# A change to a kernel

A Trainium2 kernel in Tile. Each change is traced through the code before it is run; then its result is given, and at the end why.

## The reference

~~~python
import jax, jax.numpy as jnp
from jax import lax
import numpy as np
D_MODEL = 2048
BATCH = 1
SEQ = 512
DEPTH = 1
CHUNK = 64
N_MIXERS = 2
EPS = 1e-6
SSM_EXPAND = 2
D_INNER = SSM_EXPAND * D_MODEL
SSM_HEADDIM = 64
SSM_HEADS = D_INNER // SSM_HEADDIM
SSM_GROUPS = 8
SSM_HEADS_PER_GROUP = SSM_HEADS // SSM_GROUPS
SSM_STATE = 128
SSM_CONV = 4
SSD_CHUNK = CHUNK
CONV_DIM = D_INNER + 2 * SSM_GROUPS * SSM_STATE
SSM_IN = D_INNER + CONV_DIM + SSM_HEADS
DT_MIN = 1e-3
DT_MAX = 1e-1
POOL_EXPAND = 2
D_POOL = POOL_EXPAND * D_MODEL
POOL_WINDOWS = (2, 4, 8, 16)
POOL_GROUPS = len(POOL_WINDOWS)
POOL_GROUP_DIM = D_POOL // POOL_GROUPS
kernel_name = "hybrid_ssd_multiscale_pool_trunk"
def rmsnorm(x, g):
    xf = x.astype(jnp.float32)
    y = xf * lax.rsqrt(jnp.mean(xf * xf, axis=-1, keepdims=True) + EPS)
    return (y * g.astype(jnp.float32)).astype(x.dtype)
def causal_depthwise_conv(x, w, b):
    k_taps = w.shape[0]
    length = x.shape[1]
    xp = jnp.pad(x, ((0, 0), (k_taps - 1, 0), (0, 0)))
    y = b
    for k in range(k_taps):
        y = y + xp[:, k:k + length] * w[k]
    return y
def ssd_chunked_scan(xdt, a_dt, bm, cm):
    bsz, length, g, r, p = xdt.shape
    n = bm.shape[-1]
    n_chunks = length // SSD_CHUNK
    def to_chunks(t):
        t = t.reshape((bsz, n_chunks, SSD_CHUNK) + t.shape[2:])
        return jnp.moveaxis(t, 1, 0)
    mask = jnp.tril(jnp.ones((SSD_CHUNK, SSD_CHUNK), dtype=bool))[None, :, :, None, None]
    def step(state, inp):
        xc, ac, bc, cc = inp
        cs = jnp.cumsum(ac, axis=1)
        seg = cs[:, :, None] - cs[:, None, :]
        decay = jnp.exp(jnp.where(mask, seg, -jnp.inf))
        cb = jnp.einsum("blgn,bsgn->blsg", cc, bc)
        y_diag = jnp.einsum("blsg,blsgr,bsgrp->blgrp", cb, decay, xc)
        y_off = jnp.einsum("blgn,bgrpn,blgr->blgrp", cc, state, jnp.exp(cs))
        last = cs[:, -1]
        w_in = jnp.exp(last[:, None] - cs)
        new_state = state * jnp.exp(last)[..., None, None] + jnp.einsum(
            "bsgn,bsgr,bsgrp->bgrpn", bc, w_in, xc)
        return new_state, y_diag + y_off
    state0 = jnp.zeros((bsz, g, r, p, n), jnp.float32)
    _, ys = lax.scan(step, state0, (to_chunks(xdt), to_chunks(a_dt), to_chunks(bm), to_chunks(cm)))
    return jnp.moveaxis(ys, 0, 1).reshape(bsz, length, g, r, p)
def ssm_mixer(h, w_in, conv_w, conv_b, dt_bias, a_log, d_skip, norm_g, w_out):
    bsz, length, _ = h.shape
    g, r, p, n = SSM_GROUPS, SSM_HEADS_PER_GROUP, SSM_HEADDIM, SSM_STATE
    proj = h @ w_in
    z = proj[..., :D_INNER]
    xbc = proj[..., D_INNER:D_INNER + CONV_DIM]
    dt = proj[..., D_INNER + CONV_DIM:]
    xbc = jax.nn.silu(causal_depthwise_conv(xbc, conv_w, conv_b)).astype(jnp.float32)
    xs = xbc[..., :D_INNER].reshape(bsz, length, g, r, p)
    bm = xbc[..., D_INNER:D_INNER + g * n].reshape(bsz, length, g, n)
    cm = xbc[..., D_INNER + g * n:].reshape(bsz, length, g, n)
    dt = jax.nn.softplus(dt.astype(jnp.float32) + dt_bias.astype(jnp.float32))
    dt = dt.reshape(bsz, length, g, r)
    a = -jnp.exp(a_log.astype(jnp.float32)).reshape(g, r)
    y = ssd_chunked_scan(xs * dt[..., None], dt * a, bm, cm)
    y = y + d_skip.astype(jnp.float32).reshape(g, r, 1) * xs
    y = y.reshape(bsz, length, D_INNER) * jax.nn.silu(z.astype(jnp.float32))
    y = rmsnorm(y, norm_g)
    return y.astype(h.dtype) @ w_out
def pool_mixer(h, w_in, w_group, scale, w_out):
    bsz, length, _ = h.shape
    proj = h @ w_in
    u = proj[..., :D_POOL].astype(jnp.float32).reshape(bsz, length, POOL_GROUPS, POOL_GROUP_DIM)
    gate = proj[..., D_POOL:].astype(jnp.float32)
    cs = jnp.cumsum(u, axis=1)
    pos = jnp.arange(1, length + 1, dtype=jnp.int32)
    means = []
    for gi, win in enumerate(POOL_WINDOWS):
        c = cs[:, :, gi]
        shifted = jnp.pad(c, ((0, 0), (win, 0), (0, 0)))[:, :length]
        cnt = jnp.minimum(pos, win).astype(jnp.float32)[None, :, None]
        means.append((c - shifted) / cnt)
    mixed = jnp.stack(means, axis=2) - u
    mixed = jnp.einsum("blgc,gcd->blgd", mixed, w_group.astype(jnp.float32))
    mixed = mixed.reshape(bsz, length, D_POOL) * scale.astype(jnp.float32)
    y = mixed * jax.nn.silu(gate)
    return y.astype(h.dtype) @ w_out
def setup_inputs(seed: int = 0) -> dict:
    key = jax.random.key(seed)
    ks = jax.random.split(key, 20)
    n_a = (DEPTH + N_MIXERS - 1) // N_MIXERS
    n_b = DEPTH // N_MIXERS
    f32 = jnp.float32
    x = jax.random.normal(ks[0], (BATCH, SEQ, D_MODEL), f32)
    ln_g = 1.0 + 0.05 * jax.random.normal(ks[1], (DEPTH, D_MODEL), f32)
    final_g = 1.0 + 0.05 * jax.random.normal(ks[2], (D_MODEL,), f32)
    ssm_w_in = jax.random.normal(ks[3], (n_a, D_MODEL, SSM_IN), f32) * D_MODEL ** -0.5
    ssm_conv_w = jax.random.normal(ks[4], (n_a, SSM_CONV, CONV_DIM), f32) * SSM_CONV ** -0.5
    ssm_conv_b = 0.01 * jax.random.normal(ks[5], (n_a, CONV_DIM), f32)
    u_dt = jax.random.uniform(ks[6], (n_a, SSM_HEADS), f32)
    dt0 = jnp.exp(u_dt * (np.log(DT_MAX) - np.log(DT_MIN)) + np.log(DT_MIN))
    ssm_dt_bias = dt0 + jnp.log(-jnp.expm1(-dt0))
    ssm_a_log = jnp.log(jax.random.uniform(ks[7], (n_a, SSM_HEADS), f32, 1.0, 16.0))
    ssm_d = 1.0 + 0.1 * jax.random.normal(ks[8], (n_a, SSM_HEADS), f32)
    ssm_norm_g = 1.0 + 0.05 * jax.random.normal(ks[9], (n_a, D_INNER), f32)
    ssm_w_out = jax.random.normal(ks[10], (n_a, D_INNER, D_MODEL), f32) * D_INNER ** -0.5
    pool_w_in = jax.random.normal(ks[11], (n_b, D_MODEL, 2 * D_POOL), f32) * D_MODEL ** -0.5
    pool_w_group = jax.random.normal(ks[12], (n_b, POOL_GROUPS, POOL_GROUP_DIM, POOL_GROUP_DIM), f32) * POOL_GROUP_DIM ** -0.5
    pool_scale = 1.0 + 0.1 * jax.random.normal(ks[13], (n_b, D_POOL), f32)
    pool_w_out = jax.random.normal(ks[14], (n_b, D_POOL, D_MODEL), f32) * D_POOL ** -0.5
    return {"x": x, "ln_g": ln_g, "final_g": final_g,
            "ssm_w_in": ssm_w_in, "ssm_conv_w": ssm_conv_w, "ssm_conv_b": ssm_conv_b,
            "ssm_dt_bias": ssm_dt_bias, "ssm_a_log": ssm_a_log, "ssm_d": ssm_d,
            "ssm_norm_g": ssm_norm_g, "ssm_w_out": ssm_w_out,
            "pool_w_in": pool_w_in, "pool_w_group": pool_w_group,
            "pool_scale": pool_scale, "pool_w_out": pool_w_out}
def reference(x, ln_g, final_g, ssm_w_in, ssm_conv_w, ssm_conv_b, ssm_dt_bias, ssm_a_log,
              ssm_d, ssm_norm_g, ssm_w_out, pool_w_in, pool_w_group, pool_scale, pool_w_out):
    for i in range(DEPTH):
        j = i // N_MIXERS
        hn = rmsnorm(x, ln_g[i])
        if i % N_MIXERS == 0:
            x = x + ssm_mixer(hn, ssm_w_in[j], ssm_conv_w[j], ssm_conv_b[j], ssm_dt_bias[j],
                              ssm_a_log[j], ssm_d[j], ssm_norm_g[j], ssm_w_out[j])
        else:
            x = x + pool_mixer(hn, pool_w_in[j], pool_w_group[j], pool_scale[j], pool_w_out[j])
    return rmsnorm(x, final_g)
_drawn_inputs = setup_inputs
def setup_inputs(seed=0):
    import zlib
    import numpy as np
    out = dict(_drawn_inputs(seed))
    spreads = {}
    factors = {'ssm_conv_b': 5.767}
    for name, (base, spread) in spreads.items():
        noise = np.random.default_rng([zlib.crc32(name.encode()), seed]).standard_normal(out[name].shape)
        drawn = base * np.exp(spread * noise) if base else spread * noise
        out[name] = __import__('jax').numpy.asarray(drawn.astype(out[name].dtype))
    for name, factor in factors.items():
        out[name] = (out[name] * factor).astype(out[name].dtype)
    return out
~~~

## The kernel

This version passes the check below. Parts that the changes do not touch are left out, as marked.

~~~python
from contextlib import ExitStack
import numpy as np
import concourse.bass as bass
import concourse.tile as tile
from concourse import mybir
from concourse._compat import with_exitstack
from concourse.masks import make_identity
F32 = mybir.dt.float32
F32R = mybir.dt.float32r
AF = mybir.ActivationFunctionType
ALU = mybir.AluOpType
MANUAL = {mybir.EngineType.PE, mybir.EngineType.SP, mybir.EngineType.Pool}
P = 128
L = 512
DM = 2048
KT = DM // P
DI = 4096
G = 8
H = 64
HD = 64
NC = L // P
UPG = 4
NU = G * UPG
EPS = 1e-6
KH = KT // 2
LH = L // 2
@with_exitstack
def mamba_layer(ctx: ExitStack, tc: tile.TileContext, d: dict, out: bass.AP):
    nc = tc.nc
    V, S, T, Q = nc.vector, nc.scalar, nc.tensor, nc.gpsimd
    sl = slice(None)
    ctx.enter_context(tc.manual_schedule(engines=MANUAL))
    urgent = tc.high_priority
    const = ctx.enter_context(tc.tile_pool(name="const", bufs=1))
    wp = ctx.enter_context(tc.tile_pool(name="wp", bufs=3))
    dram = ctx.enter_context(tc.tile_pool(name="dram", bufs=1, space=bass.MemoryType.DRAM))
    def psum(name, bufs):
        return tc.tile_pool(name=name, bufs=bufs, space=bass.MemoryType.PSUM)
    ps_mm = ctx.enter_context(psum("ps_mm", 2))
    ph1 = ExitStack()
    sp = ph1.enter_context(tc.tile_pool(name="ssd", bufs=1))
    phx = ExitStack()
    xp = phx.enter_context(tc.tile_pool(name="xhat", bufs=1, side="right"))
# ... lines 44 to 48 left out
    lng = const.tile([P, KT], F32, name="lng")
    S.dma_start(lng, d["lng"])
    one = const.tile([P, 1], F32, name="one")
    V.memset(one, 1.0)
    S.activation(one, one, AF.Identity)
    par = const.tile([P, 48 * 5 + 2 * NU], F32, name="par")
# ... lines 55 to 57 left out
    ng = par[:, 240 + NU:240 + 2 * NU]
    dab = const.tile([P, 2 * H], F32, name="dab")
    dtb, expa = dab[:, 0:H], dab[:, H:2 * H]
    RB = {"ra": 3, "rb": 1, "rc": 2}
    def load_piece(src, shape, name="ra"):
        raw = wp.tile(shape, F32, name=name, bufs=RB[name])
        nc.sync.dma_start(raw, src)
        return raw
    def split_piece(raw, shape, pool, names=("hi", "lo"), bufs=None):
        hi = pool.tile(shape, F32R, name=names[0], bufs=bufs)
        lo = pool.tile(shape, F32R, name=names[1], bufs=bufs)
        S.copy(out=hi, in_=raw)
        V.tensor_tensor(out=lo, in0=raw, in1=hi, op=ALU.subtract)
        return hi, lo
    def rsqrt_small(dst, ssq, pool, n, width, tag, bufs=1):
        v = pool.tile([P, width], F32, name=f"{tag}_v", bufs=bufs)
        V.tensor_scalar(out=v, in0=ssq, scalar1=1.0 / n, scalar2=EPS, op0=ALU.mult, op1=ALU.add)
# ... lines 75 to 78 left out
        V.tensor_tensor(out=t, in0=r, in1=r, op=ALU.mult)
        V.tensor_tensor(out=t, in0=t, in1=v, op=ALU.mult)
        V.tensor_scalar(out=t, in0=t, scalar1=-0.5, scalar2=1.5, op0=ALU.mult, op1=ALU.add)
        V.tensor_tensor(out=dst, in0=r, in1=t, op=ALU.mult)
    yscr = [dram.tile([P, UPG, L], F32, name=f"yscr{g}") for g in range(G)]
    cscr = dram.tile([H, L], F32, name="cscr")
    escr = dram.tile([H, 2 * P], F32, name="escr")
    NPL = 8
    seq = [(("B", 0), ("C", 0))]
    for u in range(NU):
        if u % UPG == 2 and u + 2 < NU:
            seq.append((("B", u // UPG + 1), ("C", u // UPG + 1)))
        seq.append((("x", u), ("z", u)))
    plain = [s for pair in (seq[0], seq[1], seq[2], seq[3]) for s in pair]
    quads = seq[NPL // 2:]
    tile_of = {"z": 0, "x": 32, "B": 64, "C": 72}
    QS = 28
    at = {s: i * KT for i, s in enumerate(plain)}
    for i, pair in enumerate(quads):
        for s in pair:
            at[s] = NPL * KT + i * QS
# ... lines 100 to 107 stand in the diff
    opieces = {}
    rtag = ("ra", "ra", "rb", "rc")
    def w_half(s, half):
        kind, i = s
        return d["wi"][tile_of[kind] + i, :, half * 8:half * 8 + 8, :]
    def get_piece(n):
        if n < 2 * NPL and n not in pieces:
# ... lines 115 to 121 stand in the diff
    xr = sp.tile([P, L + 3], F32, name="xr")
    def load_x(k2):
        raw = xp.tile([P, 2, L], F32, name=f"s{k2}")
        n = 2 if k2 else 1
        for j in range(0, 2, n):
            nc.sync.dma_start(raw[:, j:j + n, :], d["xT"][:, 2 * k2 + j:2 * k2 + j + n, :])
        return raw
    def split_x(k2, raw):
        for j in range(2):
            k = 2 * k2 + j
            S.activation(xh[:, k, :], raw[:, j, :], AF.Identity, scale=lng[:, k:k + 1])
            V.scalar_tensor_tensor(out=xl[:, k, :], in0=raw[:, j, :], scalar=lng[:, k:k + 1],
                                   in1=xh[:, k, :].bitcast(F32), op0=ALU.mult, op1=ALU.subtract)
    sx = const.tile([P, L], F32, name="sx")
    ssq = const.tile([P, 2 * NC], F32, name="ssq")
    def square_x(i):
        raw = xp.tile([P, DM // 2], F32, name=f"s{8 + i % 4}")
        nc.sync.dma_start(raw, d["x"][i // 2 * P:(i // 2 + 1) * P, (i % 2) * (DM // 2):(i % 2 + 1) * (DM // 2)])
        S.activation(raw, raw, AF.Square, accum_out=ssq[:, i:i + 1])
    def mm_k(ps, w, k8, k):
        hi, lo = w
        T.matmul(ps, hi[:, k8, :], xh[:, k, :], start=k == 0, stop=False)
        T.matmul(ps, hi[:, k8, :], xl[:, k, :], start=False, stop=False)
        T.matmul(ps, lo[:, k8, :], xh[:, k, :], start=False, stop=k == KT - 1)
    ps_bc = [ps_yo.tile([P, L], F32, name="yo"), ps_yd.tile([P, L], F32, name="yd")]
    w0, raws, xraw, dts = {}, {}, {}, {}
    def bc_raw(t, half):
        raws[t, half] = wp.tile(WSH, F32, name=rtag[2 * half + t], bufs=RB[rtag[2 * half + t]])
        names, bufs = (("h1h", "h1l"), 1) if t and half else (("hi", "lo"), None)
        w0[t, half] = [wp.tile(WSH, F32R, name=n, bufs=bufs) for n in names]
    def bc_load(t, half, c):
        nc.sync.dma_start(raws[t, half][:, c, :], w_half(plain[t], half)[:, c, :])
    def bc_split(t, half, c):
        raw, (hi, lo) = raws[t, half], w0[t, half]
        S.copy(out=hi[:, c, :], in_=raw[:, c, :])
        V.tensor_tensor(out=lo[:, c, :], in0=raw[:, c, :], in1=hi[:, c, :], op=ALU.subtract)
    q0, q1 = slice(0, 4), slice(4, 8)
    for t in range(2):
        bc_raw(t, 0)
    bc_load(0, 0, q0)
    xraw[0] = load_x(0)
    bc_load(1, 0, q0)
    xraw[1] = load_x(1)
    bc_load(0, 0, q1)
    bc_load(1, 0, q1)
    xraw[2] = load_x(2)
    for k in range(KT):
        if k == 0:
            bc_split(0, 0, q0)
            split_x(0, xraw[0])
            bc_split(1, 0, q0)
        elif k % 2 == 0:
# ... lines 174 to 176 left out
        if k == 2:
            for t in range(2):
                bc_split(t, 0, q1)
# ... lines 180 to 187 left out
        if k == 6:
            for t in range(2):
                bc_split(t, 1, q0)
            xraw[6] = load_x(6)
            xraw[7] = load_x(7)
        if k == 8:
            for t in range(2):
                bc_split(t, 1, q1)
        if k == 10:
            nc.sync.dma_start(par, d["par"])
            get_piece(4)
            wd = xp.tile([P, KT, HD], F32, name="s0")
# ... lines 200 to 205 left out
    ident = const.tile([P, P], F32, name="ident")
    make_identity(nc, ident)
    mask = const.tile([P, 3, P], F32, name="mask")
    Q.memset(mask, 1.0)
    for i in (0, 1):
        Q.affine_select(out=mask[:, i, :], in_=mask[:, i, :], compare_op=ALU.is_ge, fill=0.0, base=0,
                        pattern=[[1, P]], channel_multiplier=-1)
    tri = mask[:, 0, :]
    ones = const.tile([P, P], F32, name="ones")
    Q.memset(ones, 1.0)
    Q.memset(xr[:, 0:3], 0.0)
    rtok = const.tile([P, NC], F32, name="rtok")
    rbc = const.tile([P, L], F32, name="rbc")
    def x_norm():
        st4 = const.tile([P, NC], F32, name="st4")
        V.tensor_tensor(out=st4, in0=ssq[:, 0::2], in1=ssq[:, 1::2], op=ALU.add)
        rsqrt_small(rtok, st4, const, DM, NC, "rx")
        diag = sp.tile([P, NC, P], F32, name="z", bufs=2)
        for c in range(NC):
            V.tensor_scalar(out=diag[:, c, :], in0=ident, scalar1=rtok[:, c:c + 1], scalar2=None, op0=ALU.mult)
        def rest():
            prb = ps_tr.tile([P, L], F32, name="tr")
            for c in range(NC):
                T.matmul(prb[:, c * P:(c + 1) * P], ones, diag[:, c, :], start=True, stop=True)
            V.tensor_copy(out=rbc, in_=prb)
        return rest
    dt = const.tile([P, NC, H], F32, name="dt")
    cs = const.tile([P, NC, H], F32, name="cs")
    nwl = const.tile([P, NC, H], F32, name="nwl")
    win = const.tile([P, 2, H], F32, name="win")
    dts["raw"] = wd
    def dt_load():
        wd = dts["raw"]
        wa = [sp.tile([P, KT // 2, P], F32R, name=n) for n in ("csb", "m")]
        for i in range(2):
            c = slice(i * 8, i * 8 + 8)
            S.copy(out=wa[i][:, :, 0:H], in_=wd[:, c, :])
            V.tensor_tensor(out=wa[i][:, :, H:P], in0=wd[:, c, :], in1=wa[i][:, :, 0:H], op=ALU.subtract)
        dts["w"] = wa
    def dt_mm():
        ps = ps_tr.tile([P, L], F32, name="tr")
        for k in range(KT):
            w = dts["w"][k // 8][:, k % 8, :]
            T.matmul(ps, w, xh[:, k, :], start=k == 0, stop=False)
            T.matmul(ps, w, xl[:, k, :], start=False, stop=k == KT - 1)
        dr = sp.tile([P, L], F32, name="sn")
        with urgent():
            V.tensor_tensor(out=dr, in0=ps, in1=rbc, op=ALU.mult)
        dts["r"] = dr
    def dt_softplus():
        pt = ps_tr.tile([P, NC, P], F32, name="tr")
        for c in range(NC):
            T.transpose(pt[:, c, :], dts["r"][:, c * P:(c + 1) * P], ident)
        t0 = sp.tile([P, NC, H], F32, name="z", bufs=2)
        t1 = sp.tile([P, NC, H], F32, name="bt", bufs=2)
        t2 = sp.tile([P, NC, H], F32, name="z", bufs=2)
        with urgent():
            V.tensor_tensor(out=t0, in0=pt[:, :, 0:H], in1=dtb.unsqueeze(1).to_broadcast([P, NC, H]), op=ALU.add)
            V.tensor_tensor(out=t0, in0=pt[:, :, H:P], in1=t0, op=ALU.add)
        V.scalar_tensor_tensor(out=t1, in0=t0, scalar=-1.0, in1=t0, op0=ALU.mult, op1=ALU.max)
        S.activation(t1, t1, AF.Exp, scale=-1.0)
        V.tensor_scalar(out=t2, in0=t1, scalar1=2.0, scalar2=None, op0=ALU.add)
        V.reciprocal(t2, t2)
        V.tensor_tensor(out=t1, in0=t1, in1=t2, op=ALU.mult)
        V.tensor_tensor(out=t2, in0=t1, in1=t1, op=ALU.mult)
        q = sp.tile([P, NC, H], F32, name="bt", bufs=2)
        V.tensor_scalar(out=q, in0=t2, scalar1=1.0 / 17, scalar2=None, op0=ALU.mult)
        for n in (15, 13, 11, 9, 7, 5, 3):
            V.scalar_tensor_tensor(out=q, in0=q, scalar=1.0 / n, in1=t2, op0=ALU.add, op1=ALU.mult)
        V.scalar_tensor_tensor(out=q, in0=q, scalar=1.0, in1=t1, op0=ALU.add, op1=ALU.mult)
        V.tensor_scalar(out=t0, in0=t0, scalar1=0.0, scalar2=None, op0=ALU.max)
        V.scalar_tensor_tensor(out=dt, in0=q, scalar=2.0, in1=t0, op0=ALU.mult, op1=ALU.add)
        S.activation(expa, expa, AF.Exp)
        V.scalar_tensor_tensor(out=t1, in0=dt, scalar=-1.0, in1=expa.unsqueeze(1).to_broadcast([P, NC, H]),
                               op0=ALU.mult, op1=ALU.mult)
# ... lines 281 to 291 left out
        V.tensor_copy(out=win[:, 1, :], in_=nwl[:, 1, :])
# ... lines 293 to 307 left out
        V.tensor_scalar(out=ca, in0=xr[:, 3:L + 3], scalar1=convw[:, t, 3:4], scalar2=convb[:, t:t + 1],
                        op0=ALU.mult, op1=ALU.add)
# ... lines 310 to 315 left out
    def normed(ps):
        V.tensor_tensor(out=xr[:, 3:L + 3], in0=ps, in1=rbc, op=ALU.mult)
    def split(src, shape, name, bufs=1):
        hi = sp.tile(shape, F32R, name=name + "h", bufs=bufs)
        lo = sp.tile(shape, F32R, name=name + "l", bufs=bufs)
        S.copy(out=hi, in_=src)
        V.tensor_tensor(out=lo, in0=src, in1=hi, op=ALU.subtract)
        return hi, lo
    gr = [dict() for _ in range(G)]
    un = [dict() for _ in range(NU)]
    def g_b(g):
        gr[g]["B"] = conv_silu(32 + g, "bc")
    def g_bt(g):
        pbt = ps_tr.tile([P, 2, P], F32, name="tr")
        for c in range(2):
            T.transpose(pbt[:, c, :], gr[g]["B"][:, c * P:(c + 1) * P], ident)
        Bt = sp.tile([P, 2, P], F32, name="bt", bufs=2)
        with urgent():
            S.copy(out=Bt, in_=pbt)
        gr[g]["Bt"] = Bt
    def g_c(g):
        gr[g]["C"] = conv_silu(40 + g, "bc")
        gr[g]["Cs"] = split(gr[g]["C"][:, LH:L], [P, LH], "cst", 2)
    def g_cb(g, i):
# ... lines 340 to 343 left out
        s0 = slice(i * 2 * P, i * 2 * P + P)
        s1 = slice(i * 2 * P + P, (i + 1) * 2 * P)
        T.matmul(pcb[:, 0::2, :], B[:, s0], C[:, i * 2 * P:(i + 1) * 2 * P], start=True, stop=True)
        T.matmul(pcb[:, 1, :], B[:, s1], C[:, s1], start=True, stop=True)
        with urgent():
            V.tensor_tensor(out=gr[g]["cbm"][:, i], in0=pcb, in1=mask, op=ALU.mult)
# ... lines 350 to 356 left out
    def u_decay(u):
        csb, h0, cbm = un[u]["csb"], 2 * u, gr[u // UPG]["cbm"]
        m = sp.tile([P, 2, 6, P], F32, name="m")
        for i in range(2):
            for hh in range(2):
# ... lines 362 to 364 left out
                S.activation(m[:, i, hh, :], la, AF.Relu, scale=-1.0, bias=cs[:, 2 * i, h:h + 1])
                S.activation(m[:, i, 2 + hh, :], lb, AF.Relu, scale=-1.0, bias=cs[:, 2 * i + 1, h:h + 1])
                S.activation(m[:, i, 4 + hh, :], lb, AF.Exp, bias=nwl[:, 2 * i, h:h + 1])
        S.activation(m[:, :, 0:4, :], m[:, :, 0:4, :], AF.Exp, scale=-1.0)
        m6 = m.rearrange("p c (b h) l -> p (c b) h l", h=2)
        V.tensor_tensor(out=m6, in0=m6, op=ALU.mult,
# ... lines 371 to 374 left out
    def u_xt(u):
        xs, h0 = un[u]["xs"], 2 * u
        pt = ps_tr.tile([P, NC, 2, HD], F32, name="tr")
        for c in range(NC):
            T.transpose(pt[:, c], xs[:, c * P:(c + 1) * P], ident)
        xd = sp.tile([P, NC, 2, HD], F32, name="xd")
        with urgent():
            V.tensor_tensor(out=xd, in0=pt, in1=dt[:, :, h0:h0 + 2].unsqueeze(3).to_broadcast([P, NC, 2, HD]),
                            op=ALU.mult)
        xw = sp.tile([P, 2, 2, HD], F32, name="xw")
        V.tensor_tensor(out=xw, in0=xd[:, 0:2],
                        in1=win[:, :, h0:h0 + 2].unsqueeze(3).to_broadcast([P, 2, 2, HD]), op=ALU.mult)
        un[u]["xd"], un[u]["xw"] = xd, xw
    def u_state(u):
        pyo = ps_yo.tile([P, 3, P], F32, name="yo")
        Bt, xw = gr[u // UPG]["Bt"], un[u]["xw"]
        for c in range(2):
            T.matmul(pyo[:, 2, :], Bt[:, c, :], xw[:, c].rearrange("p h d -> p (h d)"), start=c == 0, stop=c == 1)
        with urgent():
            un[u]["sts"] = split(pyo[:, 2, :], [P, P], "sts")
        un[u]["pyo"] = pyo
    def u_yd(u):
        pyd = ps_yd.tile([P, 2, 2 * P], F32, name="yd")
        xs, x, m = un[u]["xs"], un[u]["xd"], un[u]["m"]
        for i in range(2):
            for hh in range(2):
                r = slice(hh * HD, hh * HD + HD)
                T.matmul(pyd[r, i, :], x[:, 2 * i, hh, :], m[:, i, hh::4, :],
                         start=i == 0, stop=False, skip_group_check=True)
            for hh in range(2):
                r = slice(hh * HD, hh * HD + HD)
                T.matmul(pyd[r, i, P:2 * P], x[:, 2 * i + 1, hh, :], m[:, i, 2 + hh, :],
                         start=False, stop=i == 1, skip_group_check=True)
        y = xs
        V.scalar_tensor_tensor(out=y, in0=xs, scalar=dskip[:, u:u + 1], in1=pyd.rearrange("p c l -> p (c l)"),
                               op0=ALU.mult, op1=ALU.add)
        un[u]["y"] = y
    def u_yo(u):
# ... lines 413 to 415 left out
        T.matmul(pyo, ah, bh, start=True, stop=False)
        T.matmul(pyo, ah, bl, start=False, stop=False)
        T.matmul(pyo, al, bh, start=False, stop=True)
        V.tensor_tensor(out=ecs, in0=pyo, in1=ecs, op=ALU.mult)
        V.tensor_tensor(out=y[:, 2 * P:L], in0=y[:, 2 * P:L], in1=ecs, op=ALU.add)
        V.tensor_tensor(out=y, in0=y, in1=z, op=ALU.mult)
        nc.sync.dma_start(yscr[u // UPG][:, u % UPG, :], y)
        if u == 0:
            S.activation(sx, y, AF.Square)
        else:
            S.activation(z, y, AF.Square)
            V.tensor_tensor(out=sx, in0=sx, in1=z, op=ALU.add)
    lo_, hi_ = slice(0, LH), slice(LH, L)
    form = {}
    def x_forms(g, j):
        k = 4 * g + 2 * j
        n1, n2 = [(sp if n in ("csb", "m") else wp).tile([P, 2, L], F32, name=n, bufs=1)
                  for n in (("csb", "m"), ("h1h", "h1l"))[j]]
        for n, k0 in ((n1, k), (n2, KH + k)):
            nc.sync.dma_start(n, d["xT"][:, k0:k0 + 2, :])
            for i in range(2):
                S.activation(n[:, i, :], n[:, i, :], AF.Identity, scale=lng[:, k0 + i:k0 + i + 1])
# ... lines 438 to 440 left out
        jj = slice(2 * j, 2 * j + 2)
        t = wp.tile([P, 2, 2, LH], F32, name="rc", bufs=2)
        t1, t2 = t[:, 0], t[:, 1]
        def put(f, t):
            hi, lo = [x[:, jj, :] for x in form[f, g]]
            S.copy(out=hi, in_=t)
            V.tensor_tensor(out=lo, in0=t, in1=hi, op=ALU.subtract)
        V.tensor_tensor(out=t1, in0=n2[:, :, hi_], in1=n1[:, :, hi_], op=ALU.subtract)
        V.scalar_tensor_tensor(out=t2, in0=t1, scalar=-1.0, in1=n1[:, :, lo_], op0=ALU.mult, op1=ALU.subtract)
        put(1, t1)
        V.scalar_tensor_tensor(out=t1, in0=t2, scalar=-1.0, in1=n2[:, :, lo_], op0=ALU.mult, op1=ALU.subtract)
        put(2, t2)
        put(4, t1)
    def x_form3(j):
        kk = slice(2 * j, 2 * j + 2)
        h, lo = xh[:, kk, hi_], xl[:, kk, hi_]
        t = xr[:, 3:L + 3].rearrange("p (k l) -> p k l", k=2)
        V.tensor_tensor(out=t, in0=xh[:, kk, lo_], in1=h, op=ALU.subtract)
        V.tensor_tensor(out=t, in0=t, in1=xl[:, kk, lo_], op=ALU.add)
# ... lines 460 to 482 stand in the diff
                        (5, q_split, ("R22",)), (9, q_split, ("T2",)),
# ... lines 484 to 490 stand in the diff
            return [x[:, k % 4, :] for x in form[f, k // 4]]
        k0, tt = {11: (0, lo_), 3: (0, hi_), 12: (KH, lo_), 22: (KH, hi_)}[f]
        return [x[:, k0 + k, tt] for x in (xh, xl)]
    def product(ps, w, f, first, step):
        for k in range(KH):
            if k % 2 == 0:
                run(step + k // 2)
            hi, lo = w()
            ah, al = operand(f, k)
            T.matmul(ps, hi[:, k, :], ah, start=first and k == 0, stop=False, skip_group_check=True)
            T.matmul(ps, hi[:, k, :], al, start=False, stop=False, skip_group_check=True)
            T.matmul(ps, lo[:, k, :], ah, start=False, stop=k == KH - 1, skip_group_check=True)
    def pair(n, prev):
        b = NPL * KT + n * QS
        (kp, ip), (kq, iq) = quads[n]
        s_, r_ = ps_s.tile([P, L], F32, name="S")[:, lo_], ps_q.tile([P, LH], F32, name="R")
        sn = sp.tile([P, 2, LH], F32, name="sn")
        zq = xr[:, 3:L + 3] if kq == "C" else sp.tile([P, L], F32, name="z", bufs=2)
        W = lambda f: lambda: qs[n, f]
        product(s_, W("R11"), 11, True, b)
        A = ps_mm.tile([P, L], F32, name="mm")
        with urgent():
            S.copy(out=A[:, lo_], in_=s_)
        product(r_, W("T1"), 1, True, b + 4)
        with urgent():
            S.copy(out=sn[:, 1, :], in_=r_)
        if prev:
            prev(b + 8)
        else:
            for i in range(8, 12):
                run(b + i)
        product(r_, W("R22"), 4, False, b + 12)
        product(s_, W("T2"), 2, False, b + 16)
        with urgent():
            S.copy(out=sn[:, 0, :], in_=s_)
            V.tensor_tensor(out=zq[:, lo_], in0=r_, in1=sn[:, 0, :], op=ALU.add)
        product(A[:, lo_], W("R21"), 12, False, b + 20)
        product(s_, W("T3"), 3, False, b + 24)
        with urgent():
            V.tensor_tensor(out=zq[:, hi_], in0=s_, in1=sn[:, 1, :], op=ALU.add)
            S.copy(out=A[:, hi_], in_=s_)
        if kq == "C":
            V.scalar_tensor_tensor(out=zq, in0=zq, scalar=-1.0, in1=rbc, op0=ALU.mult, op1=ALU.mult)
            g_c(iq)
        else:
            V.tensor_tensor(out=zq, in0=zq, in1=rbc, op=ALU.mult)
            S.activation(zq, zq, AF.Silu, scale=-1.0)
            un[iq]["z"] = zq
        def last(step):
            product(A[:, hi_], W("T4"), 22, False, step)
            with urgent():
                normed(A)
            (g_b if kp == "B" else u_x)(ip)
            qs.pop(n)
        return last
    ev = {}
    def add(step, f, *a):
        ev.setdefault(step, []).append((f, a))
    for g in range(1, G):
        add(at["B", g] + (30 if ("B", g) in plain else 60), g_bt, g)
        for i in range(2):
            add(at["x", 4 * g] + 30 + 4 * i, g_cb, g, i)
    ramp = [[66, 71, 58, 75, 87, 92], [56, 65, 50, 68, 86, 92]]
    for u in range(NU):
        w = ramp[u] if u < len(ramp) else [28, 42, 56, 62, 65, 70]
# ... lines 556 to 562 stand in the diff
    def run(step):
        for f, a in ev.pop(step, ()):
            f(*a)
    def finish(n, ps):
        kind, i = plain[n]
        if kind == "z":
            z = sp.tile([P, L], F32, name="z", bufs=2)
            V.tensor_tensor(out=z, in0=ps, in1=rbc, op=ALU.mult)
            S.activation(z, z, AF.Silu)
            un[i]["z"] = z
# ... lines 573 to 595 stand in the diff
    st = {}
    def norm_a():
        with urgent():
            st["rest"] = x_norm()
    def norm_b():
        with urgent():
            st["rest"]()
        finish(0, ps_bc[0])
        finish(1, ps_bc[1])
        finish(2, st["x0"])
    add(b0 + 3, dt_load)
    add(b0 + 10, norm_a)
    add(b0 + 16, norm_b)
    add(b0 + 16, dt_mm)
    add(b0 + 44, g_bt, 0)
# ... lines 611 to 615 left out
    for n in range(2, NPL):
        ps = None
        for k in range(KT):
            if k % 8 == 0:
                get_piece(2 * n + k // 8 + 2)
            run(n * KT + k)
            if ps is None:
                ps = (ps_mm.tile([P, L], F32, name="mm") if n % 2 == 0 else
                      ps_s.tile([P, L], F32, name="S"))
            mm_k(ps, pieces[2 * n + k // 8], k % 8, k)
            if k % 8 == 7:
                del pieces[2 * n + k // 8]
        if n == 2:
            st["x0"] = ps
        else:
            finish(n, ps)
    prev = None
# ... lines 633 to 638 stand in the diff
        for k in range(n):
            (hi, lo), (yh, yl) = w[k // 2], ys[blk[k // 2]]
            hi, lo, yh, yl = hi[:, k % 2, :], lo[:, k % 2, :], yh[:, k % 2, tt], yl[:, k % 2, tt]
            T.matmul(ps, yh, hi, start=k == 0, stop=False)
            T.matmul(ps, yh, lo, start=False, stop=False)
            T.matmul(ps, yl, hi, start=False, stop=k == n - 1)
    def y_norm():
        pssq = ps_tr.tile([P, L], F32, name="tr")
# ... lines 647 to 662 stand in the diff
            run(step)
# ... lines 664 to 739 stand in the diff
            if i < n - 1:
                V.tensor_scalar(out=xg[:, c], in0=xg[:, c], scalar1=ro, scalar2=None, op0=ALU.mult)
            else:
                S.activation(xg[:, c], xg[:, c], AF.Identity, scale=ro)
            (nc.sync, nc.scalar)[i // (n - 1)].dma_start(out[t * P:(t + 1) * P, c], xg[:, c])
def layout(x, ln_g, final_g, w_in, conv_w, conv_b, dt_bias, a_log, dsk, norm_g, w_out):
    c = np.ascontiguousarray
    w = w_in[0]
    return {
        "x": c(x[0]),
        "xT": c(x[0].T.reshape(KT, P, L).transpose(1, 0, 2)),
        "lng": c(ln_g[0].reshape(KT, P).T),
        "fg": c(final_g),
        "wi": c(w[:, :10240].reshape(KT, P, 80, P).transpose(2, 1, 0, 3)),
        "wdt": c(w[:, 10240:].reshape(KT, P, H).transpose(1, 0, 2)),
        "par": c(np.concatenate([conv_w[0].reshape(4, 48, P).transpose(2, 1, 0).reshape(P, 192),
# ... lines 756 to 761 stand in the diff
           ssm_norm_g, ssm_w_out, **unused):
    import concourse.bacc as bacc
    from concourse.bass_utils import run_bass_kernel_spmd
    arrays = layout(*[np.asarray(a) for a in (x, ln_g, final_g, ssm_w_in, ssm_conv_w, ssm_conv_b,
                                              ssm_dt_bias, ssm_a_log, ssm_d, ssm_norm_g, ssm_w_out)])
    nc = bacc.Bacc("TRN2", target_bir_lowering=False, num_devices=1, dynamic_dma_scratch_size=1024)
    d = {n: nc.dram_tensor(f"in_{n}", a.shape, mybir.dt.from_np(a.dtype), kind="ExternalInput").ap()
         for n, a in arrays.items()}
    out = nc.dram_tensor("out", (L, DM), F32, kind="ExternalOutput").ap()
    with tile.TileContext(nc) as tc:
        mamba_layer(tc, d, out)
    r = run_bass_kernel_spmd(nc, [{f"in_{n}": a for n, a in arrays.items()}], core_ids=[0])
    return r.results[0]["out"].reshape(1, L, DM)
~~~

## The check

Each version is built for the chip and then run in the instruction-level simulator with its race detector on. The run must end, and the outputs must be finite and agree with the reference within bounds. A version can fail by a data race, a semaphore race, a deadlock, NaN or inf, wrong values, a read of memory that it has not written, or a refusal by the build. The simulator fills memory that was never written with NaN and refuses most reads of bytes that still belong to an earlier tile. Tile gives a tile its slot at its first write; tiles of one tag take their slots in the order in which the code first writes them, while other ready work may be reordered; a deadlock over slots is found when the kernel is built.

## Change 1, to the kernel above

~~~diff
--- before.py
+++ after.py
@@ -100,8 +100,13 @@
     END = NPL * KT + len(quads) * QS
     WSH = [P, 8, P]
     OSH = [P, 2, L]
-    blocks = [[0], [1]] + [[p, p + 1] for p in range(2, 16, 2)]
-    wo_order = [(p, s) for blk in blocks[:-1] for s in range(4) for p in blk]
+    blocks = [[0], [1], [2], (2, 3), [3, 12], (4, 5), [13], [14, 15]]
+    wo_order = [(p, s) for blk in blocks[:-1] if type(blk) is list for s in range(4) for p in blk]
+    QSH = [P, 4, LH]
+    base = [END]
+    for i, blk in enumerate(blocks):
+        late = 4 if i == 0 or type(blocks[i - 1]) is tuple else 0
+        base.append(base[-1] + (4 * QS if type(blk) is tuple else 32 * len(blk) + late))
     def wo_src(p, s):
         return d["wo"][p // 2, s, :, p % 2 * 2:p % 2 * 2 + 2, :]
     pieces = {}
@@ -115,7 +120,7 @@
             pieces[n] = split_piece(load_piece(w_half(plain[n // 2], n % 2), WSH, rtag[n % 4]), WSH, wp)
     def get_out(n, name="ra"):
         if n < len(wo_order) and n not in opieces:
-            opieces[n] = split_piece(load_piece(wo_src(*wo_order[n]), OSH, name), OSH, op if n % 4 == 3 else wp)
+            opieces[n] = split_piece(load_piece(wo_src(*wo_order[n]), OSH, name), OSH, *((op, ("oh", "ol")) if n % 4 == 3 else (wp,)))
     xh = xp.tile([P, KT, L], F32R, name="xh")
     xl = xp.tile([P, KT, L], F32R, name="xl")
     SSH = [P, 4, LH]
@@ -460,23 +465,27 @@
         V.tensor_tensor(out=t, in0=t, in1=lo, op=ALU.subtract)
         S.copy(out=h, in_=t)
         V.tensor_tensor(out=lo, in0=t, in1=h, op=ALU.subtract)
+    def q_src(n, half, tile_):
+        if n < len(quads):
+            return w_half(quads[n][tile_], half), WSH
+        i, s = divmod(n - len(quads), 4)
+        return d["wq"][oquads[i][half], s, tile_], QSH
     def q_split(n, f, own=False):
         raw = qs[n][f]
-        qs[n, f] = split_piece(raw, WSH, wp, *((("h1h", "h1l"), 1) if own else ()))
+        qs[n, f] = split_piece(raw, WSH if n < len(quads) else QSH, wp, *((("h1h", "h1l"), 1) if own else ()))
     def q_load(n, f, half, tile_, name):
-        qs.setdefault(n, {})[f] = load_piece(w_half(quads[n][tile_], half), WSH, name)
+        qs.setdefault(n, {})[f] = load_piece(*q_src(n, half, tile_), name)
     def q_fetch(n, f, old, half, tile_):
         raw = qs[n][old]
-        nc.gpsimd.dma_start(raw, w_half(quads[n][tile_], half), accum_op=ALU.add)
+        nc.gpsimd.dma_start(raw, q_src(n, half, tile_)[0], accum_op=ALU.add)
         qs[n][f] = raw
     def q_add(n, f, old, other):
         raw = qs[n][old]
         V.tensor_tensor(out=raw, in0=raw, in1=qs[n][other], op=ALU.add)
         qs[n][f] = raw
     qs = {}
-    def q_events(n):
-        b = NPL * KT + n * QS
-        e = 0 if n else 14
+    oquads = [blk for blk in blocks if type(blk) is tuple]
+    def q_events(n, b, last, e=0):
         for o, f, a in ((-38 - e, q_load, ("R11", 0, 0, "ra")), (-23 - e, q_split, ("R11", True)),
                         (-23 - e, q_fetch, ("T1", "R11", 0, 1)), (-3 - e // 2, q_split, ("T1",)),
                         (-12 - e // 2, q_load, ("R22", 1, 1, "rc")), (1 - e // 2, q_add, ("T2", "T1", "R22")),
@@ -484,7 +493,7 @@
                         (-8, q_load, ("R21", 1, 0, "rc")), (12, q_add, ("T4", "T2", "R21")),
                         (13, q_split, ("R21",)),
                         (-7, q_load, ("R12", 0, 1, "rb")), (-7, q_fetch, ("T3", "R12", 1, 1)),
-                        (17, q_split, ("T3",)), (29 if n < len(quads) - 1 else 23, q_split, ("T4",))):
+                        (17, q_split, ("T3",)), (23 if last else 29, q_split, ("T4",))):
             add(b + o, f, n, *a)
     def operand(f, k):
         if f in (1, 2, 4):
@@ -556,7 +565,7 @@
         for o, f in zip(w, (u_load, u_decay, u_xt, u_state, u_yd, u_yo)):
             add(at["x", u] + o, f, u)
     for n in range(len(quads)):
-        q_events(n)
+        q_events(n, NPL * KT + n * QS, n == len(quads) - 1, 0 if n else 14)
     for i in range(4):
         add(49 + 7 * i, x_forms, i // 2, i % 2)
         add(114 + 4 * i, x_form3, i)
@@ -573,23 +582,22 @@
         else:
             normed(ps)
             {"B": g_b, "C": g_c, "x": u_x}[kind](i)
+    def split_y(yr, k, h, lo):
+        S.activation(h, yr, AF.Identity, scale=ng[:, k:k + 1])
+        V.scalar_tensor_tensor(out=lo, in0=yr, scalar=ng[:, k:k + 1], in1=h.bitcast(F32), op0=ALU.mult,
+                               op1=ALU.subtract)
+    YB = {0: "h1", 1: "ya", 2: "yb", 3: "ya", 12: "yb", 13: "ya", 14: "yb", 15: "yc"}
     def load_y(p):
-        pool = wp if p % 4 == 0 else fp if p % 4 == 3 else op
-        yr = (wp if p == 0 else op).tile([P, 2, L], F32, name="ra" if p == 0 else "yr", bufs=RB["ra"] if p == 0 else 1)
+        n = YB[p]
+        pool = wp if n == "h1" else op if n == "ya" else fp
+        yr = (wp if p == 0 else op).tile([P, 2, L], F32, name="ra" if p == 0 else "yr", bufs=RB["ra"] if p == 0 else 2)
         nc.sync.dma_start(yr, yscr[p // 2][:, p % 2 * 2:p % 2 * 2 + 2, :])
-        bufs = 2 if p % 4 in (1, 2) else 1
-        h = pool.tile([P, 2, L], F32R, name="h1h" if p % 4 == 0 else "yh", bufs=bufs)
-        lo = pool.tile([P, 2, L], F32R, name="h1l" if p % 4 == 0 else "yl", bufs=bufs)
+        h, lo = [pool.tile([P, 2, L], F32R, name=n + c, bufs=1) for c in "hl"]
         for j in range(2):
-            kk = 2 * p + j
-            S.activation(h[:, j, :], yr[:, j, :], AF.Identity, scale=ng[:, kk:kk + 1])
-            V.scalar_tensor_tensor(out=lo[:, j, :], in0=yr[:, j, :], scalar=ng[:, kk:kk + 1],
-                                   in1=h[:, j, :].bitcast(F32), op0=ALU.mult, op1=ALU.subtract)
-        return h, lo
+            split_y(yr[:, j, :], 2 * p + j, h[:, j, :], lo[:, j, :])
+        ys[p] = h, lo
     ys = {}
-    def first_y():
-        ys[0] = load_y(0)
-    add(END - QS + 8, first_y)
+    add(END - QS + 8, load_y, 0)
     add(END - 9, get_out, 0, "rc")
     add(END - 4, get_out, 1, "rb")
     b0 = 2 * KT
@@ -633,6 +641,83 @@
     for n in range(len(quads)):
         prev = pair(n, prev)
     step = END
+    yform = {}
+    def y_forms(i, j):
+        n1, n2 = [op.tile([P, 2, L], F32, name="yr", bufs=2) for _ in range(2)]
+        for n, g in zip((n1, n2), oquads[i]):
+            nc.sync.dma_start(n, yscr[g][:, 2 * j:2 * j + 2, :])
+            for k in range(2):
+                kk = 4 * g + 2 * j + k
+                S.activation(n[:, k, :], n[:, k, :], AF.Identity, scale=ng[:, kk:kk + 1])
+        if j == 0:
+            for f in YF:
+                yform[i, f] = [op.tile(QSH, F32R, name=f"f{f}{c}") for c in "hl"]
+        jj = slice(2 * j, 2 * j + 2)
+        t = fp.tile([P, 2, 2, LH], F32, name="yt")
+        t1, t2 = t[:, 0], t[:, 1]
+        def put(f, t):
+            hi, lo = [x[:, jj, :] for x in yform[i, f]]
+            S.copy(out=hi, in_=t)
+            V.tensor_tensor(out=lo, in0=t, in1=hi, op=ALU.subtract)
+        put(11, n1[:, :, lo_])
+        V.tensor_tensor(out=t1, in0=n2[:, :, hi_], in1=n1[:, :, hi_], op=ALU.subtract)
+        put(1, t1)
+        V.scalar_tensor_tensor(out=t2, in0=t1, scalar=-1.0, in1=n1[:, :, lo_], op0=ALU.mult, op1=ALU.subtract)
+        V.tensor_tensor(out=n1[:, :, hi_], in0=n1[:, :, lo_], in1=n1[:, :, hi_], op=ALU.subtract)
+        V.scalar_tensor_tensor(out=t1, in0=t2, scalar=-1.0, in1=n2[:, :, lo_], op0=ALU.mult, op1=ALU.subtract)
+        put(4, t1)
+        put(2, t2)
+        put(12, n2[:, :, lo_])
+        put(3, n1[:, :, hi_])
+        put(22, n2[:, :, hi_])
+    YF = (11, 1, 4, 2, 12, 3, 22)
+    def oproduct(ps, i, w, f, first, step):
+        yh, yl = yform[i, f]
+        for k in range(4):
+            run(step + k)
+            hi, lo = w()
+            for t in range(2):
+                tt = slice(t * P, (t + 1) * P)
+                st, en = first and k == 0, k == 3
+                T.matmul(ps[:, t, :], yh[:, k, tt], hi[:, k, :], start=st, stop=False, skip_group_check=True)
+                T.matmul(ps[:, t, :], yl[:, k, tt], hi[:, k, :], start=False, stop=False, skip_group_check=True)
+                T.matmul(ps[:, t, :], yh[:, k, tt], lo[:, k, :], start=False, stop=en, skip_group_check=True)
+    def opair(i, s, b, prev):
+        n = len(quads) + 4 * i + s
+        s_, r_ = [ps_o.tile([P, 2, LH], F32, name="mm") for _ in range(2)]
+        W = lambda f: lambda: qs[n, f]
+        c = [slice(s * L + h * LH, s * L + h * LH + LH) for h in range(2)]
+        p0, p1 = acc[:, 0:2, c[0]], acc[:, 2:4, c[0]]
+        q0, q1 = acc[:, 0:2, c[1]], acc[:, 2:4, c[1]]
+        oproduct(s_, i, W("R11"), 11, True, b)
+        A0 = ps_mm.tile([P, 2, LH], F32, name="mm")
+        with urgent():
+            S.copy(out=A0, in_=s_)
+        oproduct(r_, i, W("T1"), 1, True, b + 4)
+        with urgent():
+            V.tensor_tensor(out=q1, in0=q1, in1=r_, op=ALU.subtract)
+        if prev:
+            prev(b + 8)
+        else:
+            for k in range(8, 12):
+                run(b + k)
+        oproduct(r_, i, W("R22"), 4, False, b + 12)
+        V.tensor_tensor(out=q0, in0=q0, in1=r_, op=ALU.subtract)
+        oproduct(s_, i, W("T2"), 2, False, b + 16)
+        with urgent():
+            V.tensor_tensor(out=q0, in0=q0, in1=s_, op=ALU.subtract)
+        oproduct(A0, i, W("R21"), 12, False, b + 20)
+        V.tensor_tensor(out=p0, in0=p0, in1=A0, op=ALU.add)
+        oproduct(s_, i, W("T3"), 3, False, b + 24)
+        A1 = ps_mm.tile([P, 2, LH], F32, name="mm")
+        with urgent():
+            S.copy(out=A1, in_=s_)
+        V.tensor_tensor(out=q1, in0=q1, in1=s_, op=ALU.subtract)
+        def last(step):
+            oproduct(A1, i, W("T4"), 22, False, step)
+            V.tensor_tensor(out=p1, in0=p1, in1=A1, op=ALU.add)
+            qs.pop(n)
+        return last
     def mm_o(ps, blk, w, t):
         tt = slice(t * P, (t + 1) * P)
         n = 2 * len(blk)
@@ -647,16 +732,43 @@
         for c in range(NC):
             T.matmul(pssq[:, c:c + 1], sx[:, c * P:(c + 1) * P], ones[:, 0:1], start=True, stop=True)
         rsqrt_small(ry, pssq[:, 0:NC], const, DI, NC, "ry")
+        V.tensor_scalar(out=rms, in0=pssq[:, 0:NC], scalar1=1.0 / DI, scalar2=EPS, op0=ALU.mult, op1=ALU.add)
+        V.tensor_tensor(out=rms, in0=rms, in1=ry, op=ALU.mult)
     ry = const.tile([P, NC], F32, name="ry")
+    rms = const.tile([P, NC], F32, name="rms")
     add(max(ev) + 8, y_norm)
     wlast = []
+    def residual(t, s):
+        xt = fp.tile([P, L], F32, name="xt", bufs=2)
+        nc.sync.dma_start(xt, d["x"][t * P:(t + 1) * P, s * L:(s + 1) * L])
+        a = acc[:, t, s * L:(s + 1) * L]
+        V.scalar_tensor_tensor(out=a, in0=xt, scalar=rms[:, t:t + 1], in1=a, op0=ALU.mult, op1=ALU.add)
     def last_piece(i):
         raw = load_piece(wo_src(blocks[-1][i % 2], i // 2), OSH)
-        hi = fp.tile(OSH, F32R, name=f"hi{i}") if i < 7 else op.tile(OSH, F32R, name="hi")
-        lo = fp.tile(OSH, F32R, name=f"lo{i}") if i < 7 else op.tile(OSH, F32R, name="lo")
+        hi, lo = [op.tile(OSH, F32R, name=f"f{YF[i]}{c}" if i < 7 else "o" + c) for c in "hl"]
         S.copy(out=hi, in_=raw)
         V.tensor_tensor(out=lo, in0=raw, in1=hi, op=ALU.subtract)
         wlast.append((hi, lo))
+    m = 0
+    for i, blk in enumerate(blocks):
+        if type(blk) is tuple:
+            for s in range(4):
+                q_events(len(quads) + 4 * m + s, base[i] + s * QS, s == 3)
+            for j in range(2):
+                add(base[i] - (47, 30)[j], y_forms, m, j)
+            m += 1
+    sb = [i for i, blk in enumerate(blocks) if type(blk) is tuple]
+    for i in range(16):
+        add(base[sb[0]] + 4 + 16 * i, residual, i % 4, i // 4)
+    for i, (st, p) in enumerate(((base[1] + 16, 2), (base[3] + 80, 3), (base[3] + 90, 12),
+                                 (base[5] + 60, 13), (base[5] + 80, 14), (base[6] + 8, 15))):
+        add(st, load_y, p)
+    for i in range(7):
+        add(base[6] - QS + 5 + 5 * i, last_piece, i)
+    for i in sb:
+        n0 = sum(4 * len(b) for b in blocks[:i] if type(b) is list)
+        add(base[i + 1] - 9, get_out, n0, "rc")
+        add(base[i + 1] - 4, get_out, n0 + 1, "rb")
     first = [ps_s.tile([P, L], F32, name="S"), ps_mm.tile([P, L], F32, name="mm")]
     for t in range(2):
         for k in range(2):
@@ -664,76 +776,80 @@
             step += 1
         mm_o(first[t], blocks[0], [opieces[0]], t)
     prev(step)
+    prev = None
     step += 4
     phx.close()
     op = ctx.enter_context(tc.tile_pool(name="op", bufs=1, side="right"))
-    acc = [op.tile([P, DM], F32, name=f"acc{t}") for t in range(NC)]
+    acc = op.tile([P, NC, DM], F32, name="acc")
     ps_o = None
     fp = None
     n0 = 0
+    m = 0
     for kb, blk in enumerate(blocks[:-1]):
+        if type(blk) is tuple:
+            assert step == base[kb], (step, base[kb])
+            for s in range(4):
+                prev = opair(m, s, step, prev)
+                step += QS
+            m += 1
+            continue
         nb = len(blk)
         for s in range(4):
             for t in range(NC):
                 if t % 2 == 0 and (nb == 2 or t == 0):
-                    get_out(n0 + 2 + t // 2)
-                if kb == 1 and s > 1 and t == 2:
-                    get_out(n0 + 3)
-                if kb > 3 and s % 2 and t == 1 and len(wlast) < 7:
-                    last_piece(len(wlast))
+                    n = n0 + 2 + t // 2
+                    if n < sum(4 * len(b) for b in blocks[:kb + (kb + 1 not in sb) + 1] if type(b) is list):
+                        get_out(n)
                 if kb == 0 and s == 0 and t == 1:
-                    ys[1] = load_y(1)
-                if s == 2 and t % 2 == 0 and kb and len(blocks[kb + 1]) > t // 2:
-                    p = blocks[kb + 1][t // 2]
-                    ys[p] = load_y(p)
+                    load_y(1)
                 c = slice(s * L, (s + 1) * L)
                 if first:
                     with urgent():
-                        S.copy(out=acc[t][:, c], in_=first.pop(0))
+                        S.copy(out=acc[:, t, c], in_=first.pop(0))
                     continue
                 for k in range(2 * nb):
                     run(step)
                     step += 1
-                a = acc[t][:, c]
-                if kb == 2 + t:
-                    xt = fp.tile([P, L], F32, name="xt", bufs=3)
-                    nc.sync.dma_start(xt, d["x"][t * P:(t + 1) * P, c])
-                    V.scalar_tensor_tensor(out=a, in0=a, scalar=ry[:, t:t + 1], in1=xt, op0=ALU.mult, op1=ALU.add)
+                a = acc[:, t, c]
                 ps = (ps_o or (ps_mm, ps_s)[t % 2]).tile([P, L], F32, name="S" if not fp and t % 2 else "mm")
                 mm_o(ps, blk, [opieces[n0 + i] for i in range(nb)], t)
-                if kb == 0:
-                    with urgent():
+                with urgent():
+                    if kb == 0:
                         S.copy(out=a, in_=ps)
-                elif kb <= t + 1:
-                    V.tensor_tensor(out=a, in0=ps, in1=a, op=ALU.add)
-                else:
-                    V.scalar_tensor_tensor(out=a, in0=ps, scalar=ry[:, t:t + 1], in1=a, op0=ALU.mult, op1=ALU.add)
+                    else:
+                        V.tensor_tensor(out=a, in0=ps, in1=a, op=ALU.add)
+                if prev:
+                    prev(step)
+                    step += 4
+                    prev = None
             for i in range(nb):
                 del opieces[n0 + i]
             n0 += nb
             if kb == 1 and s == 1:
-                assert not ev
                 ph1.close()
                 ps_o = ctx.enter_context(psum("ps_o", 6))
                 fp = ctx.enter_context(tc.tile_pool(name="fp", bufs=1))
                 fg = fp.tile([P, DM], F32, name="fg")
                 nc.sync.dma_start(fg, d["fg"].partition_broadcast(P))
+    assert not ev, ev
     last_piece(7)
     for t in range(NC):
         ss = fp.tile([P, 4], F32, name="ss", bufs=2)
-        xg = acc[t - 1] if t else fp.tile([P, DM], F32, name="xg")
         for s in range(4):
             ps = ps_o.tile([P, L], F32, name="mm")
             mm_o(ps, blocks[-1], wlast[2 * s:2 * s + 2], t)
-            a = acc[t][:, s * L:(s + 1) * L]
-            V.scalar_tensor_tensor(out=a, in0=ps, scalar=ry[:, t:t + 1], in1=a, op0=ALU.mult, op1=ALU.add)
+            a = acc[:, t, s * L:(s + 1) * L]
+            V.tensor_tensor(out=a, in0=ps, in1=a, op=ALU.add)
             sq = fp.tile([P, L], F32, name="sq", bufs=2)
-            S.activation(sq, a, AF.Square, accum_out=ss[:, s:s + 1])
-            V.tensor_tensor(out=xg[:, s * L:(s + 1) * L], in0=a, in1=fg[:, s * L:(s + 1) * L], op=ALU.mult)
+            S.activation(sq, a, AF.Square, scale=ry[:, t:t + 1], accum_out=ss[:, s:s + 1])
+            V.tensor_tensor(out=acc[:, max(t - 1, 0), s * L:(s + 1) * L], in0=a, in1=fg[:, s * L:(s + 1) * L],
+                            op=ALU.mult)
+        xg = acc[:, max(t - 1, 0), :]
         s1 = fp.tile([P, 1], F32, name="s1", bufs=2)
         V.tensor_reduce(out=s1, in_=ss, axis=mybir.AxisListType.X, op=ALU.add)
         ro = fp.tile([P, 1], F32, name="ro", bufs=2)
         rsqrt_small(ro, s1, fp, DM, 1, "ro", 2)
+        V.tensor_tensor(out=ro, in0=ro, in1=ry[:, t:t + 1], op=ALU.mult)
         n = 2 if t < NC - 1 else 4
         for i in range(n):
             c = slice(i * (DM // n), (i + 1) * (DM // n))
@@ -756,6 +872,7 @@
                                  conv_b[0].reshape(48, P).T, np.repeat(dsk[0], HD).reshape(NU, P).T,
                                  norm_g[0].reshape(NU, P).T], axis=1)),
         "dab": c(np.concatenate([dt_bias[0], a_log[0]])),
+        "wq": c(w_out[0].reshape(G, 4, P, 4, 2, L // 2).transpose(0, 3, 4, 2, 1, 5)),
         "wo": c(w_out[0].reshape(G, 4, P, 4, L).transpose(0, 3, 2, 1, 4)),
     }
 def kernel(x, ln_g, final_g, ssm_w_in, ssm_conv_w, ssm_conv_b, ssm_dt_bias, ssm_a_log, ssm_d,
~~~

### Trace

1. The hunks in order.
- `blocks`, `wo_order`, `base`: the out-projection now mixes list blocks of k-pairs with tuple blocks of groups (2,3) and (4,5).
- `get_out`: pieces in `op` become tags `oh`/`ol`.
- `q_src`, `q_split`, `q_load`, `q_fetch`, `q_events`: the seven-product weight stream is extended to `d["wq"]`, shape `QSH`, tags `ra`/`rb`/`rc`/`hi`/`lo`/`h1h`/`h1l`.
- `split_y`, `load_y`, `YB`: y pieces get tags `h1`, `ya`, `yb`, `yc`, and `yr` gets 2 slots.
- `y_forms`, `oproduct`, `opair`: seven forms in `f{f}h/l`, PSUM tiles `[P, 2, LH]` in `ps_o` and `ps_mm`.
- `rms`, `residual`, `last_piece`, new events, the block loop, the tail with one `acc` tile and `ry` folded in late, and the array `wq`.

2. Step counts. Quads number 36 (40 pairs less 4). `base` minus END is 0, 36, 68, 100, 212, 280, 392, 428, 492. By hand: the first loop takes 4, `prev` takes 4, and block 0 has 14 remaining tiles of 2 steps, giving 36. Blocks 1 and 2 take 32 each, giving 100, which agrees with `assert step == base[kb]`. Four `opair` calls take 112, giving 212. Block `[3, 12]` takes 64 plus the late 4, giving 280; the next tuple gives 392. Both asserts hold.

3. Do events precede the pools they use? `ph1.close()` and the creation of `fp` fall after block 1, s=1, at END+52. `load_y(2)` is at `base[1] + 16` = END+52 and runs in the next iteration. `y_forms(0,0)` is at `base[3] - 47` = END+53. `y_norm` uses `ps_tr`, at `max(ev)+8`; the last `u_yo` is at END-28+70 = END+42, so it lands at END+50, before the close. The latest event is `load_y(15)` at END+400, so `assert not ev` can hold. The name `st` is rebound by the new loop, but `norm_a`/`norm_b` ran in the plain phase, earlier in the code.

4. Space beside the `sp` pool. `op` holds acc 32 KiB, `yr` 8, `ya` 8, `oh`/`ol` 8, and 14 forms of 4 KiB = 56, which makes 112 KiB. The `xp` pool it replaces has `xh`, `xl` at 32 KiB each, plus `s0` to `s11` at 4 KiB each (forms of shape `SSH` are the same size), also 112 KiB. The exact total depends on omitted lines, but growth here is nil. At the tail `op`+`fp` lose the 56 KiB of `hi{i}`/`lo{i}` and `xg`, so they do not grow past the old sum either.

5. Slots of the form tags. `last_piece(i)` runs at END+369+5i, and the last `opair` starts at END+364. Form 11 is read to 367 and piece 0 comes at 369. Form 1 is read to 371, piece 1 at 374. Form 4 is read at 376 to 379, and piece 2 comes from `run(379)`, before the k=3 matmuls. The new `f4h` write must wait for those matmuls; they do not depend on it, and Scalar and Vector are outside `MANUAL`, so the write can be held back. With three `ra` slots the SP queue does not close a cycle. Form 22 is last read at 394 to 397, piece 6 at 399.

6. Algebra of the forms. f11 = Y1lo, f1 = Y2hi−Y1hi, f2 = −f1−Y1lo, f4 = −f2−Y2lo, f3 = Y1lo−Y1hi. Weights are T1 = W00+W01, T2 = T1+W11, T3 = W01+W11, T4 = T2+W10. Then A0 = W00·Y1lo+W10·Y2lo. The sum r_+s_ is −(W01·Y1lo+W11·Y2lo), and q0 subtracts both. q1 subtracts T1's product and the final s_, also negative, and A1 yields the hi half. Signs agree. `wq` transposes to (G, s, tile, P, k, 256), which matches `q_src`.

7. Scaling. `rms` = v·v^-½ = √v, so `ry`·(sum + `rms`·x) = normed sum + x. The Square takes `scale=ry`, and `ro` is multiplied by `ry`. This is consistent.

8. PSUM written-bits in `oproduct`. The tile is `ps_o.tile([P, 2, LH], F32)`, 2·256·4 = 2048 bytes, exactly one bank, and both t=0 and t=1 write all 128 partitions of it. The start flag is `st, en = first and k == 0, k == 3`, with no term in t. Is the second start harmless?
Trace `oproduct(s_, i, W("R11"), 11, True, b)`:
- k=0, t=0: start=True writes columns 0–255, then two matmuls add. Bits 0–255 are set.
- k=0, t=1: start=True. The Trainium skill's "PSUM — Partial Sum Buffer" says such a matmul clears the bits over the whole 2 KiB bank on the quadrants written, data untouched. Bits 0–255 are now clear; 256–511 become set.
- k=1, t=0: start=False onto clear bits, so it overwrites. The k=0 sum of t=0 is lost.
- k=2, 3: normal adds. t=0 ends with k=1..3 only; t=1 is complete.
TensorE is in manual order, so this sequence is fixed.

9. Could single-shot use excuse it, as in `g_cb`? No: there each region has one matmul with start and stop. `u_yd` does accumulate two column regions in one bank, and it uses `start=i == 0` so that the second region never starts. That relies on the bank-wide clear. `skip_group_check=True` in `oproduct` silences the group check, so it raises nothing.

10. Size of the loss. The same happens with `r_` in the T1 product. For every `opair` (2 groups × 4 s), token tiles 0 and 2 miss one of four k-tiles from the R11 and T1 products. A0 lacks W00·Y1lo for 128 rows of K; q0 and q1 no longer cancel the W00 terms, and A1 inherits the defect through `s_`. These are order-one errors relative to the terms, and finite, because the dropped part is replaced by real matmul results.

11. Seeds in `A0`/`A1`. The first `A0` and `A1` take `ps_mm` banks last written over all 512 columns by `mm_o`, and no later matmul in those banks starts, so the bits are set and start=False adds onto the ScalarE copy. This holds, but the seed itself is already wrong from step 8.

12. Weighing. No build refusal, unwritten read or cycle was found in the printed lines. The double start within one bank is certain on every schedule and yields finite wrong sums in the out-projection. The forecast is that the run ends and the comparison with the reference fails.

Verdict before the run: it gives wrong values (chance of passing: 4 in 100).

### Result

The version gave wrong values.

~~~text
output 0 (1, 512, 2048): relative error 1.678e-01 (under 2e-2 is asked for); farthest at (0, 0, 1401): -3.224929094314575 for 0.9892687201499939
~~~

## Trying a fix

Step 8 found it. The relative error 1.678e-01 against 2e-2 is that loss, and (0, 0, 1401) lies in token tile 0, in the W01/W11 half of s=2. `oproduct` needs one bank-wide clear per tile, so `st` must also require `t == 0`.

~~~diff
--- before.py
+++ after.py
@@ -679,5 +679,5 @@
             for t in range(2):
                 tt = slice(t * P, (t + 1) * P)
-                st, en = first and k == 0, k == 3
+                st, en = first and k == 0 and t == 0, k == 3
                 T.matmul(ps[:, t, :], yh[:, k, tt], hi[:, k, :], start=st, stop=False, skip_group_check=True)
                 T.matmul(ps[:, t, :], yl[:, k, tt], hi[:, k, :], start=False, stop=False, skip_group_check=True)
~~~

The start at t=0, k=0 clears the whole bank; the t=1 half then overwrites on clear bits, and every later matmul adds. TensorE keeps this order, and `R11` and `T1` are both mended. No tile, event or instruction count changes, and the seven-product algebra checks by hand. The risk is a smaller fault in scaling, or in the bits under the `A0` and `A1` seeds, that the large error hid; this seems unlikely. Chance of passing: 93 in 100.

The patched version passed the check.

The run confirms the build, the absence of a reported race and outputs within bounds; the patched version was not run on a chip. The edit cures the fault: it drops the second start and leaves tiles, events, loop order and instruction count alone, so no overlap and no part of the change is given up. Both first products, `R11` and `T1`, go through the edited line, and the printed code shows no other place to mend.

## Why change 1 failed

The rule is the Trainium skill's PSUM page, measured on trn2: a matmul that starts clears the written-bits of the whole 2 KiB bank in the quadrants it writes, and leaves the data outside its own output. Before the change, `product` filled one column range with one start, and `u_yd` never started its second range. On a chip the double start would give wrong sums with no error.

The trace in hindsight. The forecast was right. Step 8 decided it, and step 10's account of token tiles 0 and 2 fits the token of the worst element. The step counts (36, 100, 212, 280, 392, 428), the form slots and the signs of the seven products recount correctly. Step 4 rests partly on left-out lines and gives no full total. Step 5's "the SP queue does not close a cycle" was asserted without tracing the queue. The failing run settles both for this version: it built and ran to the comparison. Step 11's seeded `A0` and `A1` remain in the patched version, whose pass supports that step in the simulator only.

To carry over. When a change puts two accumulating column regions into one PSUM bank and the same 32-partition quadrants, list the start flags in issue order. No matmul there may start while the other region still has matmuls to add, and this includes later products that continue the sum. If the sums are interleaved, only the first matmul may start. If one sum is complete before the other begins, the second may start too, since the clear leaves the first region's data.
